# A change to a kernel

A Trainium2 kernel in Tile for eight cores. Each change is traced through the code before it is run; then its result is given, and at the end why.

## The inputs

From the reference program:

~~~python
D_MODEL = 1024
BATCH = 1
SEQ = 1024
DEPTH = 1
D_CONV = 512
CONV_K = 3
N_HEADS = 8
HEAD_DIM = 64
D_ATTN = N_HEADS * HEAD_DIM
N_IDX_HEADS = 8
IDX_DIM = 64
TOPK_MAX = 256
Q_BLOCK = 128
N_BUCKETS = 32
MAX_EXACT = 16
MAX_DISTANCE = 128
D_FF = -(-8 * D_MODEL // (3 * 256)) * 256
EPS = 1e-6
PROJ_SIZES = (
    D_CONV, D_CONV, D_CONV,
    D_ATTN, HEAD_DIM, HEAD_DIM,
    N_IDX_HEADS * IDX_DIM, IDX_DIM,
    N_IDX_HEADS,
    D_MODEL, D_MODEL,
)
N_PROJ = int(sum(PROJ_SIZES))
PROJ_SPLITS = [int(v) for v in np.cumsum(PROJ_SIZES)[:-1]]
DEPTH_2 = 2
N_A = DEPTH_2 // 2
N_B = DEPTH_2 - N_A
EXPAND = 2
A_WIDTH = EXPAND * D_MODEL
POOL_WINDOWS = (2, 4, 8, 16)
N_POOL_GROUPS = len(POOL_WINDOWS)
GROUP_WIDTH = A_WIDTH // N_POOL_GROUPS
N_HEADS_2 = D_MODEL // HEAD_DIM
N_KV_HEADS = max(1, N_HEADS_2 // 8)
GQA_GROUPS = N_HEADS_2 // N_KV_HEADS
B_WIDTH = N_HEADS_2 * HEAD_DIM
WINDOW = 128
BLOCK = 128
NEG_INF = -1e30
_drawn_inputs = setup_float32
def setup_float32(seed=0):
    out = dict(first_inputs(seed))
    for name, value in second_inputs(seed + 1).items():
        if name != "x":
            out[name + "_2"] = value
    return out
def setup_float32(seed=0):
    import zlib
    import numpy as np
    out = dict(_drawn_inputs(seed))
    spreads = {}
    factors = {'b_gate': 8.0,
     'g_ffn': 4.18,
     'g_final': 2.687,
     'norm_g_2': 4.14,
     'ada_b_2': 3.817,
     'a_scale_2': 3.036,
     'kv_norm_g_2': 8.0,
     'kv_ada_b_2': 8.0,
     'b_sinks_2': 37.023,
     'rel_bias_2': 3.197}
    for name, (base, spread) in spreads.items():
        noise = np.random.default_rng([zlib.crc32(name.encode()), seed]).standard_normal(out[name].shape)
        drawn = base * np.exp(spread * noise) if base else spread * noise
        out[name] = __import__('jax').numpy.asarray(drawn.astype(out[name].dtype))
    for name, factor in factors.items():
        out[name] = (out[name] * factor).astype(out[name].dtype)
    return out
def setup_inputs():
    return {k: jnp.asarray(v).astype(jnp.bfloat16) for k, v in setup_float32(0).items()}
~~~

## The kernel

This version passes the check below. Parts that the changes do not touch are left out, as marked.

~~~python
import math
import numpy as np
import ml_dtypes
import concourse.bass as bass
from concourse import mybir
from concourse.replica_groups import get_cc_xor_peer_info
BF = mybir.dt.bfloat16
F32 = mybir.dt.float32
H16 = mybir.dt.float16
AF = mybir.ActivationFunctionType
ALU = mybir.AluOpType
AX = mybir.AxisListType
P = 128
NEG = -1e30
ALL = ("core_a", "core_b", "hbm")
GROUPS = [list(range(8))]
def input_shard_spec():
    return {
        "x": (None, ALL, None),
        "ada_w_2": (None, None, ALL),
        "ada_b_2": (None, ALL),
        "kv_ada_w_2": (None, ALL),
        "kv_ada_b_2": (ALL,),
        "w_ffn_gate": (None, None, "hbm"),
        "w_ffn_up": (None, None, "hbm"),
        "w_ffn_down": (None, "hbm", None),
    }
def _bucket(n):
    n = np.maximum(n, 0)
    large = 16 + (np.log(np.maximum(n, 1).astype(np.float32) / np.float32(16))
                  / np.float32(math.log(8)) * np.float32(16)).astype(np.int32)
    return np.where(n < 16, n, np.minimum(large, 31)).astype(np.int64)
C_CM, C_FLAG, C_W = 0, 1024, 1036
C_BAND, C_BANDH = 0, 512
# ... lines 35 to 84 left out
N_BIS = 12
RING = 9
def kernel(tc, ins, outs):
# ... lines 88 to 95 left out
    with ExitStack() as es:
        sb = es.enter_context(tc.sbuf_pool(name="sb", bufs=1))
        wp = es.enter_context(tc.sbuf_pool(name="wp", bufs=RING))
        tmp = es.enter_context(tc.sbuf_pool(name="tmp", bufs=2))
        ps = es.enter_context(tc.psum_pool(name="ps", bufs=4))
        ps2 = es.enter_context(tc.psum_pool(name="ps2", bufs=2))
        dp = es.enter_context(tc.tile_pool(name="dp", bufs=1, space=bass.MemoryType.DRAM))
        uid = [0]
        def nm(s):
            uid[0] += 1
            return f"{s}_{uid[0]}"
        cur = [sb]
        def S(shape, dt=BF, name="t", tag=None, bufs=None):
            return cur[0].tile(shape, dt, name=nm(name), tag=tag or nm(name), bufs=bufs)
        def G(shape, dt=BF, name="t"):
            return sb.tile(shape, dt, name=nm(name), tag=nm(name))
        def T(shape, dt=BF, tag="t", bufs=None):
            return tmp.tile(shape, dt, name=nm(tag), tag=tag, bufs=bufs)
        def PS(shape, dt=F32):
            return ps.tile(shape, dt, name=nm("ps"), tag="ps")
        def PS2(shape=(P, 1024), dt=F32):
            return ps2.tile(list(shape), dt, name=nm("ps2"), tag="ps2")
        DEP = mybir.DependencyInfo(mybir.DependencyClass.Sync, mybir.DependencyReason.DATA)
        NOSYNC = mybir.DependencyInfo(mybir.DependencyClass.NoSync, mybir.DependencyReason.DATA)
        issued = []
        hold = []
        def wdma(out, in_):
            d = nc.sync.dma_start(out=out, in_=in_)
            if len(issued) >= 2:
                tc.add_manual_dep(d.ins, issued[-2].ins.name, DEP, reason="two loads in flight")
            while hold:
                tc.add_manual_dep(d.ins, getattr(hold[-1], 'ins', hold.pop()).name, DEP, reason="exchange first")
            issued.append(d)
        def W8(src2d, c0, n=512, k0=0, nk=8):
            t = wp.tile([P, nk, n], BF, name=nm("w"), tag="w")
            wdma(t[:], src2d.rearrange("(k p) f -> p k f", p=P)[:, k0:k0 + nk, c0:c0 + n])
            return t
        def W4(src2d, k0, nk=4):
            t = wp.tile([P, nk, 1024], BF, name=nm("w"), tag="w")
            wdma(t[:], src2d.rearrange("(k p) f -> p k f", p=P)[:, k0:k0 + nk, :])
            return t
        mm = nc.tensor.matmul
        V = nc.vector
        xs = G([P, 1024], BF, "xs")
        nc.sync.dma_start(out=xs[:], in_=ins["x"][0])
        st16 = G([P, 2 * P], H16, "st16")
        nc.scalar.dma_start(out=st16[:], in_=stat16[:, :])
        id16, flip16 = st16[:, 0:P], st16[:, P:2 * P]
        V1 = G([16, P], BF, "V1")
        nc.scalar.dma_start(out=V1[0:8, :], in_=ins["g_mix"][:, :].flatten().rearrange("(a p) -> a p", p=P))
        warm = G([P, 1], F32, "warm")
        V.memset(warm[:], 0.0)
        nc.scalar.activation(warm[:], warm[:], AF.Exp)
        wz16 = G([P, 512], H16, "wz16")
        V.memset(wz16[:], 0.0)
        def keep_warm(n):
            t = PS([P, 512])
            for _ in range(n):
                mm(t[:], lhsT=wz16[:, 0:P], rhs=wz16[:], start=True, stop=True)
        keep_warm(16)
        w_in = ins["w_in"][0]
        wv_ = w_in.rearrange("(k p) f -> p k f", p=P)
        w_kv1 = wp.tile([P, 8, 200], BF, name=nm("w"), tag="w")
        wdma(w_kv1[:, :, 128:200], wv_[:, :, 2688:2760])
        w_iq = W8(w_in, 2176)
        wdma(w_kv1[:, :, 0:128], wv_[:, :, 2048:2176])
        w_q = W8(w_in, 1536)
        st = G([P, 2 * P + 768], BF, "st")
        nc.sync.dma_start(out=st[:], in_=stat_tab[:, :])
        ident, flip = st[:, 0:P], st[:, P:2 * P]
        nc.sync.dma_start(out=V1[8:16, :], in_=ins["c_2"][:, :].flatten().rearrange("(a p) -> a p", p=P))
        rows = [("b_gate", ins["b_gate"], 16), ("conv_w", ins["conv_w"][0], 12),
                ("g_ffn", ins["g_ffn"], 8), ("norm_g_2", ins["norm_g_2"], 16), ("a_scale_2", ins["a_scale_2"], 16),
                ("kv_norm_g_2", ins["kv_norm_g_2"], 8), ("g_final", ins["g_final"], 8), ("final_g_2", ins["final_g_2"], 8)]
        V2 = G([92, P], BF, "V2")
# ... lines 171 to 192 left out
        VT = G([P, 92], F32, "VT")
        def vec(name, k, n=1):
            return VT[:, off[name] + k:off[name] + k + n]
        off["g_mix"], off["c_2"] = 76, 84
        ph = ExitStack()
        cur[0] = ph.enter_context(tc.sbuf_pool(name="p1", bufs=1))
        def newton(v):
            r = S([P, 1], F32, "rstd")
            w = S([P, 1], F32, "rw")
            it = S([P, 1], mybir.dt.int32, "ri")
            V.tensor_scalar(it[:], v.bitcast(mybir.dt.int32), 1, None, ALU.logical_shift_right)
            V.tensor_scalar(r[:].bitcast(mybir.dt.int32), it[:], -1.0, 1597463007.0, ALU.mult, ALU.add)
            for c in (3.0, 12.0):
                V.scalar_tensor_tensor(w[:], r[:], v, r[:], ALU.mult, ALU.mult)
                V.scalar_tensor_tensor(r[:], w[:], -c, r[:], ALU.add, ALU.mult)
            return r
        def sumsq(aps, accs):
            for a, c in zip(aps, accs):
                j = T([P, a.shape[-1]], BF, "junk")
                nc.scalar.activation(j[:], a, AF.Square, scale=0.5, accum_out=c)
        def rstd_halves(aps):
            ss = S([P, 2], F32, "ss")
            sumsq(aps, [ss[:, 0:1], ss[:, 1:2]])
            return rstd_of(ss)
        def rstd_of(ss):
            v = S([P, 1], F32, "rv")
            V.tensor_scalar(v[:], ss[:, 0:1], ss[:, 1:2], 256e-6, ALU.add, ALU.add)
            return newton(v[:])
        def halves(t):
            return [t[:, 0:512], t[:, 512:1024]]
        def cast16(src):
            xn = T([P, 1024], H16, "xn")
            for a, b in zip(halves(xn), halves(src)):
                V.tensor_copy(a, b)
            return xn
        def scaleT(xn, r):
            dg = T([P, P], H16, "dg")
            V.tensor_scalar(dg[:], id16, r[:], None, ALU.mult)
            ta, tb, tc_ = PS([P, 4, P]), PS([P, 1, P]), PS([P, 3, P])
            for k in (0, 1, 2, 3, 5, 6, 7, 4):
                t = ta[:, k, :] if k < 4 else tb[:, 0, :] if k == 4 else tc_[:, k - 5, :]
                mm(t, lhsT=xn[:, k * P:(k + 1) * P], rhs=dg[:], start=True, stop=True)
            return ta, tb, tc_
        def transpose8(src_bf):
            tp = PS([P, 8, P], H16)
            for k in range(8):
                nc.tensor.transpose(tp[:, k, :], src_bf[:, k * P:(k + 1) * P], id16)
            return tp
        def gT(tp, name, out):
            ta, tb, tc_ = tp
            V.tensor_tensor(out[:, 0:4, :], ta[:], vec(name, 0, 4).unsqueeze(2).to_broadcast([P, 4, P]), ALU.mult)
            for k in range(5, 8):
                nc.scalar.activation(out[:, k, :], tc_[:, k - 5, :], AF.Copy, scale=vec(name, k))
            V.tensor_scalar(out[:, 4, :], tb[:, 0, :], vec(name, 4), None, ALU.mult)
        def modT(tp, A, B, out):
            ta, tb, tc_ = tp
            for k in range(4):
                V.tensor_scalar(out[:, k, :], ta[:, k, :], A[:, k:k + 1], B[:, k:k + 1], ALU.mult, ALU.add)
            for k in (5, 6, 7, 4):
                t = tb[:, 0, :] if k == 4 else tc_[:, k - 5, :]
                nc.scalar.activation(out[:, k, :], t, AF.Identity, bias=B[:, k:k + 1], scale=A[:, k:k + 1])
        v1p = PS([P, 8])
        mm(v1p[:], lhsT=V1[0:8, :], rhs=st16[0:8, 0:8], start=True, stop=True)
        nc.scalar.activation(VT[:, 76:84], v1p[:], AF.Copy)
        xs16 = cast16(xs)
        rstd = rstd_halves(halves(xs))
        hT = S([P, 8, P], H16, "hT")
        gT(scaleT(xs16, rstd), "g_mix", hT)
        def dup(c):
            wd = T([P, 8, 2, 64], H16, "wd")
            V.tensor_copy(wd[:], w_kv1[:, :, c:c + 64].unsqueeze(2).to_broadcast([P, 8, 2, 64]))
            return wd
        def proj_dup(dst, wd):
            for k in range(8):
                mm(dst, lhsT=wd[:, k, :, :].rearrange("p a b -> p (a b)"), rhs=hT[:, k, :], start=k == 0, stop=k == 7)
        trig = [None]
        def gather(src, f, tag=None):
            ev = S([P, 8, f], H16, "ev", tag)
            with tc.collective(replica_groups=GROUPS, shared_outs=[ev[:]], sems=1) as cc:
                (recv,) = cc.sems
                cc.remote_dma_broadcast_einops(ev[:], src, remote_sem=recv, repeat="R p f -> S p R f")
                trig[0] = cc.last_trigger
                cc.wait_inc(recv, 16, acquire=[ev[:]])
            return ev
        def exchange(parts):
            with tc.collective(replica_groups=GROUPS, shared_outs=[d for d, _ in parts], sems=len(parts),
                               alternate_barrier_sems=True) as cc:
                for arm in tc.SwitchCoreId([mybir.EngineType.Pool], n=128):
                    pi = get_cc_xor_peer_info(arm.logical, 1, node_id_4=arm.node_id_4)
                    for sem, (d, s_) in zip(cc.sems, parts):
                        cc.remote_dma(d, s_, remote_sem=sem, pid=pi.peer_pid, routing_id=pi.peer_routing_id,
                                      dma_engine_mask=pi.peer_dma_mask)
                    n = pi.peer_dma_mask.bit_count()
                for sem, (d, _) in zip(cc.sems, parts):
                    cc.wait_inc(sem, n, acquire=[d])
        pik = S([P, P], H16, "pik")
        kk = PS([P, P])
        proj_dup(kk[:], dup(128))
        V.tensor_copy(pik[:], kk[:])
        ev_ik = gather(pik[:], P)
        hold.append(trig[0])
        trig_ik = trig[0]
        vw = PS([P, 72])
        for k in range(8):
            mm(vw[:, 64:72], lhsT=hT[:, k, :], rhs=w_kv1[:, k, 192:200], start=k == 0, stop=k == 7)
        iws = S([P, 8], F32, "iws")
        V.tensor_copy(iws[:], vw[:, 64:72])
        diw = S([P, 8, P], H16, "diw")
        for h in range(8):
            V.tensor_scalar(diw[:, h, :], id16, iws[:, h:h + 1], None, ALU.mult)
        iqT = S([P, 8, P], H16, "iqT")
        qT = S([P, 8, P], H16, "qT")
        nc.gpsimd.memset(iqT[:], 0.0)
        nc.gpsimd.memset(qT[:], 0.0)
        def projT(dst, w, sc):
            pq = PS([P, 4, P])
            for i in range(4):
                for k in range(8):
                    mm(pq[:, i, :], lhsT=w[:, k, i * P:(i + 1) * P], rhs=hT[:, k, :], start=k == 0, stop=k == 7)
            for b in range(2):
                pr = slice(b * 64, b * 64 + 64)
                d = dst[pr].rearrange("p (a b) f -> p b a f", b=2)[:, b]
                if b or dst is qT:
                    nc.scalar.activation(d, pq[pr], AF.Copy, scale=sc)
                else:
                    V.tensor_scalar(d, pq[pr], sc, None, ALU.mult)
        projT(iqT, w_iq, 1.0)
        pkv = S([P, 192], H16, "pkv")
        kk2 = PS([P, P])
        proj_dup(kk2[:], dup(0))
        vw2 = PS([P, 64])
        for k in range(8):
            mm(vw2[:], lhsT=hT[:, k, :], rhs=w_kv1[:, k, 64:128], start=k == 0, stop=k == 7)
        nc.scalar.activation(pkv[:, 0:P], kk2[:], AF.Copy)
        nc.scalar.activation(pkv[:, P:192], vw2[:], AF.Copy)
        ev_kv = gather(pkv[:], 192)
        projT(qT, w_q, 0.125)
        cvp = PS([P, 8])
        mm(cvp[:], lhsT=V1[0:16, :], rhs=st16[0:16, 8:16], start=True, stop=True)
        nc.scalar.activation(VT[:, 84:92], cvp[:], AF.Copy)
        csT = S([P, 8], H16, "csT")
        th = S([P, 8], F32, "th")
        cv = vec("c_2", 0, 8)
        nc.scalar.activation(th[:], cv, AF.Tanh, scale=0.5)
        nc.gpsimd.tensor_scalar(th[:], th[:], 1.0, 0.5, ALU.add, ALU.mult)
        nc.gpsimd.tensor_tensor(csT[:], th[:], cv, ALU.mult)
        v2p = PS([P, 76])
        mm(v2p[:], lhsT=V2[0:76, :], rhs=st16[0:76, 0:76], start=True, stop=True)
        nc.scalar.activation(VT[:, 0:76], v2p[:], AF.Copy)
        dcw = S([P, 12, P], H16, "dcw")
        for i in range(12):
            nc.gpsimd.tensor_scalar(dcw[:, i, :], id16, vec("conv_w", i), None, ALU.mult)
        rot_ik = S([P, 8, P], H16, "rot_ik")
        rot_kv = S([P, 8, 192], H16, "rot_kv")
        for j in range(8):
            idx = (pid + (j + 1)) % 8
            V.tensor_copy(rot_ik[:, j, :], ev_ik[:, bass.ds(idx, 1), :].rearrange("p a f -> p (a f)"))
        for j in range(8):
# ... lines 351 to 354 left out
        tc.add_manual_dep(d.ins, trig_ik.ins.name, DEP, reason="exchange first")
        sc_ps = PS2()
        s_sb = S([P, 1024], F32, "s_sb", "sbuf0", 1)
        ext = S([P, 4], F32, "ext")
        dpb, rlb = {}, {}
        def s_qk(i):
            hf, h = i // 8, i % 8
            pr = slice((h % 2) * 64, (h % 2) * 64 + 64)
            dpb[i] = PS([P, 512])
            mm(dpb[i][:], lhsT=iqT[:, h, :], rhs=rot_ik[:, hf * 4:(hf + 1) * 4, :], start=True, stop=True)
        def s_relu(i):
            rl = rlb[i] = T([P, 512], H16, "rl", 4)
            if i and (i % 2 == 0 or i in (11, 13)):
                nc.scalar.activation(rl[:], dpb.pop(i)[:], AF.Relu)
            else:
                V.tensor_scalar(rl[:], dpb.pop(i)[:], 0.0, None, ALU.max)
        def s_sum(i):
            hf, h = i // 8, i % 8
            cs = slice(hf * 512, (hf + 1) * 512)
            mm(sc_ps[:, cs], lhsT=diw[:, h, :], rhs=rlb.pop(i)[:], start=h == 0, stop=h == 7)
        def s_ext(hf):
            cs = slice(hf * 512, (hf + 1) * 512)
            V.tensor_tensor_reduce(s_sb[:, cs], sc_ps[:, cs], cm[:, cs], 1.0, -3e38, ALU.add, ALU.max, ext[:, hf:hf + 1])
            V.tensor_reduce(ext[:, 2 + hf:3 + hf], sc_ps[:, cs], AX.X, ALU.min)
        with tc.manual_schedule(engines={mybir.EngineType.PE, mybir.EngineType.DVE, mybir.EngineType.Activation}):
# ... lines 380 to 382 left out
                    s_relu(i)
                if i >= 3:
                    s_sum(i - 3)
                if i == 11:
                    s_ext(0)
            s_ext(1)
        r1p = PS([8, 384])
        mm(r1p[:], lhsT=rb1[:], rhs=st[0:32, 256:640], start=True, stop=True)
        r2p = PS([16, 384])
        mm(r2p[:], lhsT=rb2[:], rhs=st[0:33, 640:1024], start=True, stop=True)
        R1 = S([8, 384], H16, "R1")
        nc.scalar.activation(R1[:], r1p[:], AF.Copy)
        R2 = S([16, 384], BF, "R2")
        nc.scalar.activation(R2[:], r2p[:], AF.Copy)
        R1d = dp.tile([8, 384], H16, name="R1d", tag="R1d")
        R2d = dp.tile([16, 384], BF, name="R2d", tag="R2d")
# ... lines 399 to 403 left out
        hi = S([P, 1], F32, "hi")
        lo = S([P, 1], F32, "lo")
        V.tensor_tensor(hi[:], ext[:, 0:1], ext[:, 1:2], ALU.max)
        V.tensor_tensor(lo[:], ext[:, 2:3], ext[:, 3:4], ALU.min)
        nrm = S([P, 1], F32, "nrm")
        V.tensor_scalar(nrm[:], hi[:], lo[:], 1e-30, ALU.subtract, ALU.max)
        V.reciprocal(nrm[:], nrm[:])
        nb = S([P, 1], F32, "nb")
        V.scalar_tensor_tensor(nb[:], lo[:], -1.0, nrm[:], ALU.mult, ALU.mult)
        s16 = S([P, 1024], H16, "s16")
        nc.scalar.activation(s16[:], s_sb[:], AF.Relu, bias=nb[:], scale=nrm[:])
        sP = S([P, 1024], F32, "sP")
        nc.gpsimd.tensor_scalar(sP[:], s_sb[:], lo[:], -1.0, ALU.subtract, ALU.max)
        cjunk = S([P, 1024], BF, "cjunk")
        cnt = S([P, N_BIS], F32, "cnt")
        fail = S([P, N_BIS], F32, "fail")
        chi = S([P, 1], F32, "chi")
# ... lines 421 to 423 left out
        for i in range(N_BIS):
            step = 2.0 ** -(i + 2)
            c = cnt[:, i:i + 1]
            V.tensor_scalar(cjunk[:], s16[:], mid[:], None, ALU.is_ge, ALU.add, accum_out=c)
            V.tensor_scalar(inc[:], c, 255.5, 2.0 * step, ALU.is_ge, ALU.mult)
            V.scalar_tensor_tensor(mid[:], inc[:], 0.0 if i == N_BIS - 1 else -step, mid[:], ALU.add, ALU.add)
# ... lines 430 to 433 left out
        V.tensor_scalar(fail[:], cnt[:], 255.5, None, ALU.is_lt)
        V.tensor_tensor_reduce(fail[:], cnt[:], fail[:], 1.0, 248.0, ALU.mult, ALU.max, chi[:])
        j8 = S([P, 8], F32, "j8")
        thr = S([P, 1], F32, "thr")
        V.scalar_tensor_tensor(j8[:], flags[:, 4:12], chi[:], m8[:], ALU.is_equal, ALU.mult, accum_out=thr[:])
        V.tensor_scalar(thr[:], thr[:], flags[:, 1:2], flags[:, 2:3], ALU.mult, ALU.add)
        am = S([P, 1024], BF, "am")
        V.tensor_scalar(am[:], sP[:], thr[:], NEG, ALU.is_lt, ALU.mult)
        wc = [W8(w_in, 512 * i) for i in range(3)]
        pcv = []
        for i in range(3):
            pc = PS([P, 4, P])
            for j in range(4):
                for k in range(8):
                    mm(pc[:, j, :], lhsT=wc[i][:, k, j * P:(j + 1) * P], rhs=hT[:, k, :], start=k == 0, stop=k == 7)
            pcv.append(pc)
            if i == 0:
                cb = S([P, 4, P], F32, "cb")
                nc.scalar.activation(cb[:], pc[:], AF.Copy)
            if i == 1:
                cc_sb = S([P, 4, P], F32, "cc_sb")
                nc.scalar.activation(cc_sb[:], pc[:], AF.Copy)
        uT = S([P, 4, P + 2], H16, "uT")
        cx_sb = T([P, 4, P], F32, "mb")
        nc.scalar.activation(cx_sb[:], pcv[2][:], AF.Copy)
        nc.gpsimd.tensor_tensor(uT[:, :, 2:P + 2], cc_sb[:], cx_sb[:], ALU.mult)
        uh = S([P, 4, 2], H16, "uh")
# ... lines 461 to 463 left out
        nc.gpsimd.tensor_scalar(uT[:, :, 0:2],
                                evh[:, bass.ds(pidx, 1), :].rearrange("p a (c b) -> p (a c) b", b=2),
                                flags[:, 0:1], None, ALU.mult)
        hbg = S([P, 16], F32, "hbg")
        nc.gpsimd.tensor_scalar(hbg[:], vec("b_gate", 0, 16), 0.5, None, ALU.mult)
        gth = S([P, 16, P], H16, "gth")
        for q4 in range(4):
            wg = W8(w_in, 2760 + 512 * q4)
            pg = PS([P, 4, P])
            for j in range(4):
                for k in range(8):
                    mm_last = mm(pg[:, j, :], lhsT=wg[:, k, j * P:(j + 1) * P], rhs=hT[:, k, :], start=k == 0, stop=k == 7)
            last_gate = mm_last
            for j in range(4):
                c = q4 * 4 + j
                nc.scalar.activation(gth[:, c, :], pg[:, j, :], AF.Tanh, bias=hbg[:, c:c + 1], scale=0.5)
        mrgA = S([P, 8, P], F32, "mrgA")
        yaT = S([P, 4, P], H16, "yaT")
# ... lines 482 to 485 left out
        ADA = ((ins["ada_w_2"][0], 0, 384), (ins["ada_w_2"][1], 384, 384), (ins["kv_ada_w_2"][:, :], 768, 256))
        def conv_out():
            yc = PS([P, 4, P])
            for j in range(4):
                for kk_ in range(3):
                    mm(yc[:, j, :], lhsT=dcw[:, kk_ * 4 + j, :], rhs=uT[:, j, kk_:kk_ + P], start=kk_ == 0, stop=kk_ == 2)
            yc_sb = T([P, 4, P], F32, "mb")
            nc.scalar.activation(yc_sb[:], yc[:], AF.Copy)
            nc.gpsimd.tensor_tensor(yaT[:], yc_sb[:], cb[:], ALU.mult)
        def branch_a(hf):
            pa = PS([P, 4, P])
            for j in range(4):
                for k in range(4):
                    mm(pa[:, j, :], lhsT=wba[:, k, (hf * 4 + j) * P:(hf * 4 + j + 1) * P], rhs=yaT[:, k, :],
                       start=k == 0, stop=k == 3)
            pa_sb = T([P, 4, P], F32, "sg")
            nc.scalar.activation(pa_sb[:], pa[:], AF.Copy)
            mA = mrgA[:, hf * 4:(hf + 1) * 4, :]
            nc.gpsimd.tensor_tensor(mA, gth[:, hf * 4:(hf + 1) * 4, :], pa_sb[:], ALU.mult)
            nc.gpsimd.tensor_tensor(mA, mA, pa_sb[:], ALU.add)
        def ada_out():
            ard = dp.tile([1, 1024], F32, name="ard", tag="ard")
            aal = dp.tile([8, 1024], F32, name="aal", tag="aal")
            nc.gpsimd.dma_start(out=ard[:], in_=arow[:])
            from concourse.kernels.custom_comms.mesh import tile_mesh_allgather_device
            tile_mesh_allgather_device(tc, aal[:], ard[:], replica_groups=GROUPS)
            return aal
# ... lines 513 to 520 left out
        def qk(h):
            pr = slice((h % 2) * 64, (h % 2) * 64 + 64)
            lg = lgs[h] = PS2()
            mm(lg[:, 0:512], lhsT=qT[:, h, :], rhs=rot_kv[:, 0:4, 0:P], start=True, stop=True)
            mm(lg[:, 512:1024], lhsT=qT[:, h, :], rhs=rot_kv[:, 4:8, 0:P], start=True, stop=False)
            mm(lg[:, 768:1024], lhsT=flip16, rhs=F1[:, h, :], start=False, stop=True)
        def soft(h):
            ls = T([P, 1024], F32, "ls")
            V.tensor_tensor_reduce(ls[:], lgs.pop(h)[:], am[:], -1.0, 3e38, ALU.add, ALU.min, nmx[:, h:h + 1])
            pe = pes[h] = T([P, 1024], H16, "pe")
            nc.scalar.activation(pe[:], ls[:], AF.Exp, bias=nmx[:, h:h + 1], scale=-1.0, accum_out=esum[:, h:h + 1])
        def turn(h):
            tp = transpose8(pes.pop(h))
            pT = pTs[h] = T([P, 8, P], H16, "pT")
            V.tensor_copy(pT[:], tp[:])
        def pv(h):
            pT = pTs.pop(h)
            for j in range(8):
                mm(o_ps[:, h, :], lhsT=pT[:, j, :], rhs=rot_kv[:, j, P:192], start=j == 0, stop=j == 7)
            V.reciprocal(rs[:, h:h + 1], esum[:, h:h + 1])
            nc.scalar.activation(at[:, h * 64:(h + 1) * 64], o_ps[:, h, :], AF.Copy, scale=rs[:, h:h + 1])
        def pair(k):
            atp = PS([P, P], H16)
            nc.tensor.transpose(atp[:], at[:, k * P:(k + 1) * P], id16)
            V.tensor_copy(atT[:, k, :], atp[:])
        def ada(u):
            i, k = u // 8, u % 8
            src, c0, n = ADA[i]
            if k == 0:
                was[i] = W8(src, 0, n)
                pas[i] = PS([1, n])
                mm(pas[i][:], lhsT=one[:], rhs=abr[:, c0:c0 + n], start=True, stop=False)
            mm(pas[i][:], lhsT=csT[:, k:k + 1], rhs=was[i][:, k, :], start=False, stop=k == 7)
            if k == 7:
                nc.scalar.activation(arow[:, c0:c0 + n], pas[i][:], AF.Copy)
# ... lines 556 to 595 left out
        def rowmm(lhs_list, src2d, post):
            nk = len(lhs_list)
            for hf in range(2):
                ws = [W8(src2d, hf * 512, 512, k0, min(8, nk - k0)) for k0 in range(0, nk, 8)]
                po = PS([P, 512])
                for k in range(nk):
                    mm(po[:], lhsT=lhs_list[k], rhs=ws[k // 8][:, k % 8, :], start=k == 0, stop=k == nk - 1)
                post(hf, slice(hf * 512, (hf + 1) * 512), po)
# ... lines 604 to 622 left out
        h2T = S([P, 2, 8, P], H16, "h2T", "hA")
# ... lines 624 to 629 left out
        def gu(c, slots, pts):
            if c not in wgu:
                n = 512 if c < 8 else 384
                wg_, wu_ = W8(ins["w_ffn_gate"][0], P * c, n), W8(ins["w_ffn_up"][0], P * c, n)
                for i in range(n // P):
                    wgu[c + i] = (wg_, wu_, i * P)
            for w, pt in zip(wgu[c][0:2], pts):
                o0 = wgu[c][2]
                for k in range(8):
                    i = mm(pt, lhsT=w[:, k, o0:o0 + P], rhs=h2T[:, slots, k, :], start=k == 0, stop=k == 7)
                gu_done.append(i)
        def act(c, n, pg, pu):
            sg = T([P, 2, 2, P], F32, "sg")
            nc.scalar.activation(sg[:, 0:n], pg[:, 0:n], AF.Silu)
            act_done.append(V.tensor_tensor(fT[:, c:c + n], sg[:, 0:n], pu[:, 0:n], ALU.mult))
        early = [(PS([P, 2, 2, P]), PS([P, 2, 2, P])) for _ in range(2)]
        with tc.manual_schedule(engines={mybir.EngineType.PE}):
# ... lines 647 to 667 left out
        for l in range(2):
            v24 = G([P, 24], F32, "v24")
            nc.gpsimd.tensor_copy(v24[:].rearrange("p (s c) -> p s c", c=3), aT[:, :, 3 * l:3 * l + 3])
            A = G([P, 8], F32, "A")
# ... lines 672 to 679 left out
        nc.gpsimd.tensor_copy(a16[:], a64[:])
        def bcast(src, ident_, rows_, dt, name, tag=None, scale=1.0):
            g = S([P, 1024], dt, name, tag)
            n = src.shape[0]
            for hf in range(2):
                pb = PS([P, 512])
                for i in range(4):
                    r = rows_[hf * 4 + i]
                    mm(pb[:, i * P:(i + 1) * P], lhsT=ident_[0:n, r:r + 1].to_broadcast([n, P]), rhs=src[:], start=True, stop=True)
                nc.scalar.activation(g[:, hf * 512:(hf + 1) * 512], pb[:], AF.Copy, scale=scale)
            return g
        def gate_rows(l):
            return [8 * s_ + 3 * l + c for s_, c in ((5, 1), (5, 2), (6, 0), (6, 1), (6, 2), (7, 0), (7, 1), (7, 2))]
# ... lines 693 to 697 left out
        tc.add_manual_dep(d.ins, act_done[0].ins.name, DEP, reason="exchange first")
# ... lines 699 to 701 left out
        ss = S([P, 4], F32, "ss4")
        def pair_rows(lhs, src2d, nk, add, post, fin):
            snd, rcv = S([P, 1024], F32, "snd", "snd"), S([P, 1024], F32, "rcv", "rcv")
            ws = []
            with tc.manual_schedule(engines={mybir.EngineType.PE, mybir.EngineType.DVE, mybir.EngineType.Activation}):
                for slot in (1, 0):
# ... lines 708 to 718 left out
                    if slot:
                        exchange([(rcv[:, c], snd[:, c]) for c in (slice(0, 512), slice(512, 1024))])
                        for c in (slice(0, 512), slice(512, 1024)):
                            V.tensor_tensor(rcv[:, c], rcv[:, c], add[:, c], ALU.add)
                fin()
        haT = S([P, 8, P], H16, "haT", "hB")
        xb = S([P, 1024], F32, "xb", "res", 3)
        y16 = T([P, 1024], H16, "xn")
        def post_ffn(hf, cs, po, rcv):
            V.tensor_tensor(x2[:, cs], po[:], rcv[:, cs], ALU.add)
            V.tensor_tensor(y2[:, cs], x2[:, cs], gfin[:, cs], ALU.mult)
            sumsq([x2[:, cs], y2[:, cs]], [ss[:, hf:hf + 1], ss[:, 2 + hf:3 + hf]])
            V.tensor_copy(y16[:, cs], y2[:, cs])
        wide = []
        def norms():
            wide.append(bcast(a16, id16, gate_rows(0), H16, "gate", "gate"))
            wide.append(bcast(V2, ident, [off["final_g_2"] + i for i in range(8)], BF, "ffin"))
            keep_warm(11)
            va = S([P, 1], F32, "va")
            V.tensor_scalar(va[:], ss[:, 0:1], ss[:, 1:2], 256e-6, ALU.add, ALU.add)
            vg = S([P, 1], F32, "vg")
            V.tensor_tensor(vg[:], ss[:, 2:3], ss[:, 3:4], ALU.add)
            V.scalar_tensor_tensor(vg[:], va[:], 1e-6, vg[:], ALU.mult, ALU.add)
            rab = newton(vg[:])
            modT(scaleT(y16, rab), sA[0], sh[0], haT)
            ra = newton(va[:])
            nc.gpsimd.tensor_scalar(xb[:], y2[:], ra[:], None, ALU.mult)
        pair_rows(lambda k, slot: fT[:, k, slot, :], ins["w_ffn_down"][0], 11, x1, post_ffn, norms)
        gate0, ffin = wide
        wa_in = ins["a_w_in_2"][0]
        u = S([P, 2048], H16, "u", "m0")
        for q4 in range(4):
            w = W8(wa_in, 512 * q4)
            pu = PS([P, 512])
            for k in range(8):
                mm(pu[:], lhsT=haT[:, k, :], rhs=w[:, k, :], start=k == 0, stop=k == 7)
            V.tensor_copy(u[:, q4 * 512:(q4 + 1) * 512], pu[:])
        hal = S([P, 2048], H16, "hal", "m1")
        with tc.collective(replica_groups=GROUPS, shared_outs=[hal[:]], sems=1) as cc:
            (recv,) = cc.sems
            cc.remote_dma_broadcast_einops(hal[:], u[112:128, :], remote_sem=recv, repeat="R p f -> S (R p) f")
            cc.wait_inc(recv, 16, acquire=[hal[:]])
        szT = S([P, 16, P], H16, "szT", "m2")
        for q4 in range(4):
            w = W8(wa_in, 2048 + 512 * q4)
            pz = PS([P, 4, P])
            for j in range(4):
                for k in range(8):
                    mm(pz[:, j, :], lhsT=w[:, k, j * P:(j + 1) * P], rhs=haT[:, k, :], start=k == 0, stop=k == 7)
            nc.scalar.activation(szT[:, q4 * 4:(q4 + 1) * 4, :], pz[:], AF.Silu)
        nc.scalar.activation(warm[:], szT[:, 15, 0:1], AF.Exp)
        pT = S([P, 16, P], H16, "poolT", "m3")
        mAT = S([P, 16, P], H16, "mAT", "fT")
        for g in range(4):
            pp = PS([P, 4, P])
            for j in range(4):
                c = (g * 4 + j) * P
                mm(pp[:, j, :], lhsT=u[:, c:c + P], rhs=ct16[:, C_BAND + g * P:C_BAND + (g + 1) * P], start=True, stop=False)
                mm(pp[:, j, :], lhsT=hal[:, c:c + P], rhs=ct16[:, C_BANDH + g * P:C_BANDH + (g + 1) * P], start=False, stop=True)
            V.tensor_copy(pT[:, g * 4:(g + 1) * 4, :], pp[:])
        for g in range(4):
            if g % 2 == 0:
                wg_ = wp.tile([P, 8, 512], BF, name=nm("w"), tag="w")
# ... lines 782 to 791 left out
        def post_pool(hf, cs, po):
            t3 = T([P, 512], F32, "sg")
            V.tensor_tensor(t3[:], po[:], gate0[:, cs], ALU.mult)
            V.tensor_tensor(x3[:, cs], t3[:], xb[:, cs], ALU.add)
            sumsq([x3[:, cs]], [ss3[:, hf:hf + 1]])
            V.tensor_copy(x316[:, cs], x3[:, cs])
        ss3 = S([P, 2], F32, "ss3")
        hkT = S([P, 8, P], H16, "hkT", "hA")
        hbT = S([P, 8, P], H16, "hbT", "hB")
        x316 = T([P, 1024], H16, "xn")
        with tc.manual_schedule(engines={mybir.EngineType.PE, mybir.EngineType.DVE, mybir.EngineType.Activation}):
            rowmm([mAT[:, k, :] for k in range(16)], ins["a_w_out_2"][0], post_pool)
            gate1 = bcast(a16, id16, gate_rows(1), H16, "gate", "gate", 0.5)
            keep_warm(12)
            rc = rstd_of(ss3)
            tp = scaleT(x316, rc)
            modT(tp, Akv, vkv, hkT)
            modT(tp, sA[1], sh[1], hbT)
        wkv = W8(ins["w_kv_2"][:, :], 0, 256)
        wkd = S([P, 8, 2, 2, 64], H16, "wkd", "m1")
        for kv in range(2):
            V.tensor_copy(wkd[:, :, kv, :, :], wkv[:, :, kv * 64:(kv + 1) * 64].unsqueeze(2).to_broadcast([P, 8, 2, 64]))
        pk = PS([P, 3, P])
        for kv in range(2):
            for k in range(8):
                mm(pk[:, kv, :], lhsT=wkd[:, k, kv, :, :].rearrange("p a b -> p (a b)"), rhs=hkT[:, k, :],
                   start=k == 0, stop=k == 7)
        for k in range(8):
            mm(pk[:, 2, :], lhsT=hkT[:, k, :], rhs=wkv[:, k, P:256], start=k == 0, stop=k == 7)
        pay2 = S([P, 3, P], H16, "pay2")
        V.tensor_copy(pay2[:], pk[:])
        ev2 = gather(pay2[:].rearrange("p a b -> p (a b)"), 384, "fT")
        cat = S([P, 3, 2, P], H16, "cat")
        nc.gpsimd.tensor_copy(cat[:, :, 1, :], pay2[:])
        V.tensor_copy(cat[:, :, 0, :], ev2[:, bass.ds(pidx, 1), :].rearrange("p o (a b) -> p (o a) b", a=3))
        wb = ins["b_w_in_2"][0]
        qbT = S([P, 8, P], H16, "qbT", "m2")
        for hf in range(2):
            w = W8(wb, hf * 512)
            pq = PS([P, 4, P])
            for j in range(4):
                for k in range(8):
                    mm(pq[:, j, :], lhsT=w[:, k, j * P:(j + 1) * P], rhs=hbT[:, k, :], start=k == 0, stop=k == 7)
            nc.scalar.activation(qbT[:, hf * 4:(hf + 1) * 4, :], pq[:], AF.Copy, scale=0.125)
        zr = S([P, 1024], F32, "zr", "m0")
        wz = [W8(wb, 1024 + hf * 512) for hf in range(2)]
        pzs = {}
        def b_z(u):
            hf, k = u // 8, u % 8
            if k == 0:
                pzs[hf] = PS([P, 512])
            pz = pzs[hf]
            mm(pz[:], lhsT=hbT[:, k, :], rhs=wz[hf][:, k, :], start=k == 0, stop=k == 7)
            if k == 7:
                cs = slice(hf * 512, (hf + 1) * 512)
                thz = T([P, 512], F32, "sg")
                nc.scalar.activation(thz[:], pz[:], AF.Tanh, scale=0.5)
                return lambda: V.scalar_tensor_tensor(zr[:, cs], thz[:], 1.0, pz[:], ALU.add, ALU.mult)
# ... lines 850 to 862 left out
        def bank16(i, half):
            return tp_all[:, i].rearrange("p a b c -> p (a b c)").bitcast(H16)[:, half * 512:half * 512 + 512]
        def head(un):
            kv, i = un // 4, un % 4
            return kv, kv * 8 + (i // 2) * 4 + i % 2, slice(un * 2, un * 2 + 2)
        def b_qk(un):
            kv, h0, _ = head(un)
            lg = lgb[un] = PS([P, 2, 256])
            mm(lg[:], lhsT=flip, rhs=F2[:, h0:h0 + 3:2, :], start=True, stop=False)
            pr = slice((un % 2) * 64, (un % 2) * 64 + 64)
            for i in range(2):
                mm(lg[:, i, :], lhsT=qbT[pr, h0 // 2 + i, :], rhs=cat[pr, kv, :, :], start=False, stop=i == 1)
        def b_soft(un):
            _, _, hs = head(un)
            lg = lgb.pop(un)
            V.tensor_reduce(mx[:, hs], lg[:], AX.X, ALU.max, negate=True)
            V.tensor_tensor(mx[:, hs], mx[:, hs], nsn[:, hs], ALU.min)
            pe = peb[un] = T([P, 2, 256], H16, "pe")
            for i in range(2):
                c = un * 2 + i
                nc.scalar.activation(pe[:, i, :], lg[:, i, :], AF.Exp, bias=mx[:, c:c + 1], accum_out=es2[:, c:c + 1])
        def b_turn(un):
            pe = peb.pop(un)
            tpp = bank16(un % 2, 0).rearrange("p (a b c) -> p a b c", a=2, b=2)
            for i in range(2):
                for blk in range(2):
                    nc.tensor.transpose(tpp[:, i, blk, :], pe[:, i, blk * P:(blk + 1) * P], id16)
            pT2 = ptb[un] = T([P, 2, 2, P], H16, "pT")
            V.tensor_copy(pT2[:], tpp)
        def b_pv(un):
            kv, h0, _ = head(un)
            pT2 = ptb.pop(un)
            for i in range(2):
                for blk in range(2):
                    mm(ov_all[:, h0 + 2 * i, :], lhsT=pT2[:, i, blk, :], rhs=cat[:, 2, blk, kv * 64:(kv + 1) * 64],
                       start=blk == 0, stop=blk == 1)
        def b_den(kv, e):
            hs = slice(kv * 8, kv * 8 + 8)
            e.tensor_tensor(den[:, hs], snf[:, hs], mx[:, hs], ALU.add)
            nc.scalar.activation(den[:, hs], den[:, hs], AF.Exp)
            e.tensor_tensor(den[:, hs], es2[:, hs], den[:, hs], ALU.add)
        def b_zr(kv, e):
            cs = slice(kv * 512, (kv + 1) * 512)
            hs = slice(kv * 8, kv * 8 + 8)
            rden = S([P, 8], F32, "rden")
            V.reciprocal(rden[:].rearrange("p (g i b) -> p g b i", b=2, i=2),
                         den[:, hs].rearrange("p (g b i) -> p g b i", b=2, i=2))
            z8 = zr[:, cs].rearrange("p (h d) -> p h d", h=8)
            e.tensor_tensor(z8, z8, rden[:].unsqueeze(2).to_broadcast([P, 8, 64]), ALU.mult)
        def b_out(kv):
            on16 = T([P, 512], H16, "on16")
            V.tensor_tensor(on16[:].rearrange("p (h d) -> p h d", h=8), ov_all[:, kv * 8:kv * 8 + 8, :],
                            zr[:, kv * 512:(kv + 1) * 512].rearrange("p (h d) -> p h d", h=8), ALU.mult)
            return on16
        def b_outT(kv, on16):
            otp = bank16(kv, 1).rearrange("p (a b) -> p a b", a=4)
            for k in range(4):
                nc.tensor.transpose(otp[:, k, :], on16[:, k * P:(k + 1) * P], id16)
            V.tensor_copy(onT[:, kv * 4:kv * 4 + 4, :], otp)
        wob, pob = [], []
        def b_wout(kv):
            for hf in range(2):
                if kv == 0:
                    wob.append(W8(ins["b_w_out_2"][0], hf * 512))
                    pob.append(PS([P, 512]))
                for k in range(kv * 4, kv * 4 + 4):
                    mm(pob[hf][:], lhsT=onT[:, k, :], rhs=wob[hf][:, k, :], start=k == 0, stop=k == 7)
        hold.append(trig[0])
        with tc.manual_schedule(engines={mybir.EngineType.PE, mybir.EngineType.DVE, mybir.EngineType.Activation}):
# ... lines 932 to 936 left out
            for un in range(8):
# ... lines 938 to 946 left out
                if un == 4:
                    b_den(0, nc.gpsimd)
                if un == 5:
                    b_zr(0, nc.gpsimd)
                if un + 3 < 8:
                    b_qk(un + 3)
                b_pv(un)
                if un in (3, 5):
                    todo.pop(0)()
                if un == 6:
                    b_den(1, nc.gpsimd)
                    on16s[0] = b_out(0)
            b_outT(0, on16s[0])
# ... lines 960 to 980 left out
        ev3 = [wp.tile([P, 7, 512], BF, name=nm("w"), tag="w") for _ in range(2)]
# ... lines 982 to 1002 left out
~~~

## The check

Each version is built for the chip and then run in the instruction-level simulator with its race detector on. The run must end, and the outputs must be finite and agree with the reference within bounds. A version can fail by a data race, a semaphore race, a deadlock, NaN or inf, wrong values, a read of memory that it has not written, or a refusal by the build. The simulator fills memory that was never written with NaN and refuses most reads of bytes that still belong to an earlier tile. Tile gives a tile its slot at its first write; tiles of one tag take their slots in the order in which the code first writes them, while other ready work may be reordered; a deadlock over slots is found when the kernel is built.

## Change 1, to the kernel above

~~~diff
--- before.py
+++ after.py
@@ -101,6 +101,7 @@
         ps2 = es.enter_context(tc.psum_pool(name="ps2", bufs=2))
         dp = es.enter_context(tc.tile_pool(name="dp", bufs=1, space=bass.MemoryType.DRAM))
         uid = [0]
+        KO = (0, 5, 1, 6, 2, 7, 3, 4)
         def nm(s):
             uid[0] += 1
             return f"{s}_{uid[0]}"
@@ -152,7 +153,7 @@
             t = PS([P, 512])
             for _ in range(n):
                 mm(t[:], lhsT=wz16[:, 0:P], rhs=wz16[:], start=True, stop=True)
-        keep_warm(16)
+        keep_warm(14)
         w_in = ins["w_in"][0]
         wv_ = w_in.rearrange("(k p) f -> p k f", p=P)
         w_kv1 = wp.tile([P, 8, 200], BF, name=nm("w"), tag="w")
@@ -263,8 +264,8 @@
             V.tensor_copy(wd[:], w_kv1[:, :, c:c + 64].unsqueeze(2).to_broadcast([P, 8, 2, 64]))
             return wd
         def proj_dup(dst, wd):
-            for k in range(8):
-                mm(dst, lhsT=wd[:, k, :, :].rearrange("p a b -> p (a b)"), rhs=hT[:, k, :], start=k == 0, stop=k == 7)
+            for k in KO:
+                mm(dst, lhsT=wd[:, k, :, :].rearrange("p a b -> p (a b)"), rhs=hT[:, k, :], start=k == KO[0], stop=k == KO[-1])
         trig = [None]
         def gather(src, f, tag=None):
             ev = S([P, 8, f], H16, "ev", tag)
@@ -293,8 +294,8 @@
         hold.append(trig[0])
         trig_ik = trig[0]
         vw = PS([P, 72])
-        for k in range(8):
-            mm(vw[:, 64:72], lhsT=hT[:, k, :], rhs=w_kv1[:, k, 192:200], start=k == 0, stop=k == 7)
+        for k in KO:
+            mm(vw[:, 64:72], lhsT=hT[:, k, :], rhs=w_kv1[:, k, 192:200], start=k == KO[0], stop=k == KO[-1])
         iws = S([P, 8], F32, "iws")
         V.tensor_copy(iws[:], vw[:, 64:72])
         diw = S([P, 8, P], H16, "diw")
@@ -307,8 +308,8 @@
         def projT(dst, w, sc):
             pq = PS([P, 4, P])
             for i in range(4):
-                for k in range(8):
-                    mm(pq[:, i, :], lhsT=w[:, k, i * P:(i + 1) * P], rhs=hT[:, k, :], start=k == 0, stop=k == 7)
+                for k in KO:
+                    mm(pq[:, i, :], lhsT=w[:, k, i * P:(i + 1) * P], rhs=hT[:, k, :], start=k == KO[0], stop=k == KO[-1])
             for b in range(2):
                 pr = slice(b * 64, b * 64 + 64)
                 d = dst[pr].rearrange("p (a b) f -> p b a f", b=2)[:, b]
@@ -321,27 +322,12 @@
         kk2 = PS([P, P])
         proj_dup(kk2[:], dup(0))
         vw2 = PS([P, 64])
-        for k in range(8):
-            mm(vw2[:], lhsT=hT[:, k, :], rhs=w_kv1[:, k, 64:128], start=k == 0, stop=k == 7)
+        for k in KO:
+            mm(vw2[:], lhsT=hT[:, k, :], rhs=w_kv1[:, k, 64:128], start=k == KO[0], stop=k == KO[-1])
         nc.scalar.activation(pkv[:, 0:P], kk2[:], AF.Copy)
         nc.scalar.activation(pkv[:, P:192], vw2[:], AF.Copy)
         ev_kv = gather(pkv[:], 192)
         projT(qT, w_q, 0.125)
-        cvp = PS([P, 8])
-        mm(cvp[:], lhsT=V1[0:16, :], rhs=st16[0:16, 8:16], start=True, stop=True)
-        nc.scalar.activation(VT[:, 84:92], cvp[:], AF.Copy)
-        csT = S([P, 8], H16, "csT")
-        th = S([P, 8], F32, "th")
-        cv = vec("c_2", 0, 8)
-        nc.scalar.activation(th[:], cv, AF.Tanh, scale=0.5)
-        nc.gpsimd.tensor_scalar(th[:], th[:], 1.0, 0.5, ALU.add, ALU.mult)
-        nc.gpsimd.tensor_tensor(csT[:], th[:], cv, ALU.mult)
-        v2p = PS([P, 76])
-        mm(v2p[:], lhsT=V2[0:76, :], rhs=st16[0:76, 0:76], start=True, stop=True)
-        nc.scalar.activation(VT[:, 0:76], v2p[:], AF.Copy)
-        dcw = S([P, 12, P], H16, "dcw")
-        for i in range(12):
-            nc.gpsimd.tensor_scalar(dcw[:, i, :], id16, vec("conv_w", i), None, ALU.mult)
         rot_ik = S([P, 8, P], H16, "rot_ik")
         rot_kv = S([P, 8, 192], H16, "rot_kv")
         for j in range(8):
@@ -386,6 +372,21 @@
                 if i == 11:
                     s_ext(0)
             s_ext(1)
+        cvp = PS([P, 8])
+        mm(cvp[:], lhsT=V1[0:16, :], rhs=st16[0:16, 8:16], start=True, stop=True)
+        nc.scalar.activation(VT[:, 84:92], cvp[:], AF.Copy)
+        csT = S([P, 8], H16, "csT")
+        th = S([P, 8], F32, "th")
+        cv = vec("c_2", 0, 8)
+        nc.scalar.activation(th[:], cv, AF.Tanh, scale=0.5)
+        nc.gpsimd.tensor_scalar(th[:], th[:], 1.0, 0.5, ALU.add, ALU.mult)
+        nc.gpsimd.tensor_tensor(csT[:], th[:], cv, ALU.mult)
+        v2p = PS([P, 76])
+        mm(v2p[:], lhsT=V2[0:76, :], rhs=st16[0:76, 0:76], start=True, stop=True)
+        nc.scalar.activation(VT[:, 0:76], v2p[:], AF.Copy)
+        dcw = S([P, 12, P], H16, "dcw")
+        for i in range(12):
+            nc.gpsimd.tensor_scalar(dcw[:, i, :], id16, vec("conv_w", i), None, ALU.mult)
         r1p = PS([8, 384])
         mm(r1p[:], lhsT=rb1[:], rhs=st[0:32, 256:640], start=True, stop=True)
         r2p = PS([16, 384])
@@ -411,7 +412,8 @@
         nb = S([P, 1], F32, "nb")
         V.scalar_tensor_tensor(nb[:], lo[:], -1.0, nrm[:], ALU.mult, ALU.mult)
         s16 = S([P, 1024], H16, "s16")
-        nc.scalar.activation(s16[:], s_sb[:], AF.Relu, bias=nb[:], scale=nrm[:])
+        nc.scalar.activation(s16[:, 0:512], s_sb[:, 0:512], AF.Identity, bias=nb[:], scale=nrm[:])
+        V.tensor_scalar(s16[:, 512:1024], s_sb[:, 512:1024], lo[:], nrm[:], ALU.subtract, ALU.mult)
         sP = S([P, 1024], F32, "sP")
         nc.gpsimd.tensor_scalar(sP[:], s_sb[:], lo[:], -1.0, ALU.subtract, ALU.max)
         cjunk = S([P, 1024], BF, "cjunk")
@@ -444,8 +446,8 @@
         for i in range(3):
             pc = PS([P, 4, P])
             for j in range(4):
-                for k in range(8):
-                    mm(pc[:, j, :], lhsT=wc[i][:, k, j * P:(j + 1) * P], rhs=hT[:, k, :], start=k == 0, stop=k == 7)
+                for k in KO:
+                    mm(pc[:, j, :], lhsT=wc[i][:, k, j * P:(j + 1) * P], rhs=hT[:, k, :], start=k == KO[0], stop=k == KO[-1])
             pcv.append(pc)
             if i == 0:
                 cb = S([P, 4, P], F32, "cb")
@@ -471,8 +473,8 @@
             wg = W8(w_in, 2760 + 512 * q4)
             pg = PS([P, 4, P])
             for j in range(4):
-                for k in range(8):
-                    mm_last = mm(pg[:, j, :], lhsT=wg[:, k, j * P:(j + 1) * P], rhs=hT[:, k, :], start=k == 0, stop=k == 7)
+                for k in KO:
+                    mm_last = mm(pg[:, j, :], lhsT=wg[:, k, j * P:(j + 1) * P], rhs=hT[:, k, :], start=k == KO[0], stop=k == KO[-1])
             last_gate = mm_last
             for j in range(4):
                 c = q4 * 4 + j
@@ -635,8 +637,8 @@
                     wgu[c + i] = (wg_, wu_, i * P)
             for w, pt in zip(wgu[c][0:2], pts):
                 o0 = wgu[c][2]
-                for k in range(8):
-                    i = mm(pt, lhsT=w[:, k, o0:o0 + P], rhs=h2T[:, slots, k, :], start=k == 0, stop=k == 7)
+                for k in KO:
+                    i = mm(pt, lhsT=w[:, k, o0:o0 + P], rhs=h2T[:, slots, k, :], start=k == KO[0], stop=k == KO[-1])
                 gu_done.append(i)
         def act(c, n, pg, pu):
             sg = T([P, 2, 2, P], F32, "sg")
@@ -731,9 +733,9 @@
             V.tensor_copy(y16[:, cs], y2[:, cs])
         wide = []
         def norms():
+            keep_warm(5)
             wide.append(bcast(a16, id16, gate_rows(0), H16, "gate", "gate"))
             wide.append(bcast(V2, ident, [off["final_g_2"] + i for i in range(8)], BF, "ffin"))
-            keep_warm(11)
             va = S([P, 1], F32, "va")
             V.tensor_scalar(va[:], ss[:, 0:1], ss[:, 1:2], 256e-6, ALU.add, ALU.add)
             vg = S([P, 1], F32, "vg")
@@ -750,8 +752,8 @@
         for q4 in range(4):
             w = W8(wa_in, 512 * q4)
             pu = PS([P, 512])
-            for k in range(8):
-                mm(pu[:], lhsT=haT[:, k, :], rhs=w[:, k, :], start=k == 0, stop=k == 7)
+            for k in KO:
+                mm(pu[:], lhsT=haT[:, k, :], rhs=w[:, k, :], start=k == KO[0], stop=k == KO[-1])
             V.tensor_copy(u[:, q4 * 512:(q4 + 1) * 512], pu[:])
         hal = S([P, 2048], H16, "hal", "m1")
         with tc.collective(replica_groups=GROUPS, shared_outs=[hal[:]], sems=1) as cc:
@@ -763,8 +765,8 @@
             w = W8(wa_in, 2048 + 512 * q4)
             pz = PS([P, 4, P])
             for j in range(4):
-                for k in range(8):
-                    mm(pz[:, j, :], lhsT=w[:, k, j * P:(j + 1) * P], rhs=haT[:, k, :], start=k == 0, stop=k == 7)
+                for k in KO:
+                    mm(pz[:, j, :], lhsT=w[:, k, j * P:(j + 1) * P], rhs=haT[:, k, :], start=k == KO[0], stop=k == KO[-1])
             nc.scalar.activation(szT[:, q4 * 4:(q4 + 1) * 4, :], pz[:], AF.Silu)
         nc.scalar.activation(warm[:], szT[:, 15, 0:1], AF.Exp)
         pT = S([P, 16, P], H16, "poolT", "m3")
@@ -813,11 +815,11 @@
             V.tensor_copy(wkd[:, :, kv, :, :], wkv[:, :, kv * 64:(kv + 1) * 64].unsqueeze(2).to_broadcast([P, 8, 2, 64]))
         pk = PS([P, 3, P])
         for kv in range(2):
-            for k in range(8):
+            for k in KO:
                 mm(pk[:, kv, :], lhsT=wkd[:, k, kv, :, :].rearrange("p a b -> p (a b)"), rhs=hkT[:, k, :],
-                   start=k == 0, stop=k == 7)
-        for k in range(8):
-            mm(pk[:, 2, :], lhsT=hkT[:, k, :], rhs=wkv[:, k, P:256], start=k == 0, stop=k == 7)
+                   start=k == KO[0], stop=k == KO[-1])
+        for k in KO:
+            mm(pk[:, 2, :], lhsT=hkT[:, k, :], rhs=wkv[:, k, P:256], start=k == KO[0], stop=k == KO[-1])
         pay2 = S([P, 3, P], H16, "pay2")
         V.tensor_copy(pay2[:], pk[:])
         ev2 = gather(pay2[:].rearrange("p a b -> p (a b)"), 384, "fT")
@@ -830,8 +832,8 @@
             w = W8(wb, hf * 512)
             pq = PS([P, 4, P])
             for j in range(4):
-                for k in range(8):
-                    mm(pq[:, j, :], lhsT=w[:, k, j * P:(j + 1) * P], rhs=hbT[:, k, :], start=k == 0, stop=k == 7)
+                for k in KO:
+                    mm(pq[:, j, :], lhsT=w[:, k, j * P:(j + 1) * P], rhs=hbT[:, k, :], start=k == KO[0], stop=k == KO[-1])
             nc.scalar.activation(qbT[:, hf * 4:(hf + 1) * 4, :], pq[:], AF.Copy, scale=0.125)
         zr = S([P, 1024], F32, "zr", "m0")
         wz = [W8(wb, 1024 + hf * 512) for hf in range(2)]
~~~

### Trace

1. The hunks:
- A tuple `KO = (0, 5, 1, 6, 2, 7, 3, 4)` is added.
- `keep_warm(16)` becomes `keep_warm(14)`, on one `ps` tile.
- `proj_dup`, `vw`, `projT` and `vw2` loop over `KO`, with `start=k == KO[0], stop=k == KO[-1]`.
- The `cvp`, `csT`, `v2p`, `VT` and `dcw` block moves below the scoring schedule.
- `s16` was one ScalarE `Relu`. Columns 0:512 become a ScalarE `Identity`, and columns 512:1024 a VectorE subtract and multiply.
- `pc`, `pg`, `gu`, the `u` projection, `pz`, `pk` and `pq` loop over `KO`.
- In `norms`, `keep_warm(11)` after the two `bcast` calls becomes `keep_warm(5)` before them.

2. `KO`. The entries are 0,5,1,6,2,7,3,4: eight values, each of 0..7 once. First trip k=0 has start true. A middle trip, k=6, has both flags false. The last trip, k=4, has stop true. Both operands use the same k, as in `lhsT=wd[:, k, ...]`, `rhs=hT[:, k, :]`, so the sum has the same eight terms. `KO` is defined before `proj_dup` and its siblings, in the same scope, and no printed line rebinds it.

3. Does the reordering disturb accumulation bits? The Trainium skill's PSUM page says that the group's first matmul clears the bits of its bank and quadrants, and that later matmuls add where the bit is set. In `projT`, `pq[:, i, :]` finishes all eight k before i advances, so the clear by group i+1 hits a finished sum. The same nesting holds in `pc`, `pg`, `pz` and `pk` (columns 0, 1, then 2). In `gu`, one `pt` gets all its eight before the next. The old start at k==0 is also `KO[0]`, but the old stop at k==7 would have come sixth; it is now k==4, the last issued. No group is left open.

4. Does any loop over `KO` read a slice that is not yet written? `gT` writes `out[:, 0:4]`, then 5, 6, 7 on ScalarE and 4 on VectorE. Matmul 2 of the new order reads `hT[:, 5, :]`, which is written by `nc.scalar.activation(out[:, k, :], ...)`. All writes precede the readers in program order and Tile tracks them. `modT` gives `haT`, `hkT` and `hbT` all eight slices likewise. `h2T` is written in lines left out, ahead of the `gu` calls, and its indices stay within 0..7.

5. `keep_warm`. `mm(t[:], lhsT=wz16[:, 0:P], rhs=wz16[:], start=True, stop=True)` writes a tile that nobody reads. Fewer trips alter no data.

6. The move inside `norms`. Could the slot order of `ps` (4 slots) close a cycle under the manual schedule? The old order of PS tiles at `fin` is four `pb` (two per `bcast`), then the warm tile, then three from `scaleT`. The new order is warm, four `pb`, then three. The warm tile is freed by its own last matmul and needs no other engine. Each `pb` is freed by the activation that follows it. The earlier tiles come from `pair_rows`, partly left out; their readers, `post_ffn` among them, are written before `fin()`. A tile that needs only PE to be freed adds no wait on later work. No cycle appears in the printed lines.

7. The moved block: who reads its products in between? It writes `VT[:, 84:92]`, `VT[:, 0:76]`, `th`, `csT` and `dcw`. The printed code between the old and new places holds the `rot_ik` copies, `s_qk`, `s_relu`, `s_sum` and `s_ext`. They read `ev_ik`, `rot_ik`, `iqT`, `dpb`, `diw`, `rlb`, `sc_ps` and `cm`. None calls `vec`. Lines 351 to 354 and 380 to 382 are left out, so nothing is claimed of them.

8. Later readers of the block. `vec("b_gate", 0, 16)` at `hbg`, `dcw` in `conv_out`, and `csT` in `ada` all come after the new place. Within the block `cvp` still precedes `th` and `v2p` precedes `dcw`. `vec("g_mix", ...)` in the first `gT` reads `VT[:, 76:84]`, written by the unmoved `v1p` copy. Every read still follows its write.

9. Slots for the moved tiles. `cvp` and `v2p` now follow the sixteen `dpb` tiles and precede `r1p` and `r2p`. Each `dpb` is released by its `s_sum` partner's `s_relu`, more exactly by the `s_relu(i)` that pops it. Both new occupants are read by the next ScalarE line. With four slots this cannot lock. The operands are unchanged, and the gpsimd operands `th`, `cv` and `id16` are in SBUF.

10. `s16`, legality. The line `V.tensor_scalar(s16[:, 512:1024], s_sb[:, 512:1024], lo[:], nrm[:], ALU.subtract, ALU.mult)` has two fp32 `[P, 1]` scalars of one dtype, with input and output in SBUF. Both are written above: `lo` by `ALU.min`, `nrm` by `V.reciprocal`. The two writes cover 0:512 and 512:1024, that is all 1024 columns that the bisection reads.

11. `s16`, arithmetic on live entries. The ScalarE form is s·nrm + (−lo·nrm), the VectorE form is (s−lo)·nrm. They differ only in rounding. `lo` is the minimum of `sc_ps` over both halves, before the mask is added, so an unmasked entry gives a value at or above about 0, and at most 1, since `hi` is the largest masked sum. For these entries the old `Relu` did almost nothing.

12. What then did `Relu` clamp? `V.tensor_tensor_reduce(s_sb[:, cs], sc_ps[:, cs], cm[:, cs], 1.0, -3e38, ALU.add, ALU.max, ...)` stores score plus `cm` in fp32. `cm` is filled from `_core_table`, which is left out, so its exact constant is not seen. The printed signs are `NEG = -1e30`, the starting value −3e38 for the maximum, and the clamp `nc.gpsimd.tensor_scalar(sP[:], s_sb[:], lo[:], -1.0, ALU.subtract, ALU.max)`, which only matters for entries below `lo`. The input shards give each core 128 of 1024 rows, so on most cores some columns lie in the future.

13. Run one masked entry with −1e30, taking hi − lo = 10 as an example: nrm = 0.1. Old: Relu(−1e29) = 0, stored as fp16 0. New on ScalarE: Identity(−1e29). New on VectorE: (−1e30 − lo)·0.1 = −1e29. The destination `s16` is `H16`, whose largest finite magnitude is 65504. The stored value is −inf unless the conversion saturates; the Trainium skill does not say that it does. Only a range above about 1.5e25 would keep the quotient in fp16, which scores of this kind do not reach.

14. Would the −inf spoil the numbers? `V.tensor_scalar(cjunk[:], s16[:], mid[:], None, ALU.is_ge, ALU.add, accum_out=c)` gives 0 for −inf ≥ mid, and 0 for the old 0 against a positive mid. Counts stay finite. The final mask `am` uses `sP`, which is clamped at −1. Lines 421 to 423 and 430 to 433 are left out; they may use `s16` for `m8`. The printed selection would reach the right result, so wrong output values are not the forecast. The fault is the non-finite intermediate itself, written to `s16` and read by twelve bisection passes.

15. Weighing. The `KO` loops, the warm-up counts and the moved block close on their own lines. The unclamped conversion to fp16 is the one open place. With a mask of the size of `NEG` it makes −inf in `s16` on every schedule, before any output exists. What remains uncertain is the unseen constant in `cm`, and whether an infinity that every later comparison absorbs is refused. The forecast is infinity on the way, at the `s16` write or its first read.

Verdict before the run: it produces NaN or inf (chance of passing: 27 in 100).

### Result

The version produced NaN or inf.

~~~text
concourse.bass_interp.WorkerFailure: Worker process crashed during simulation: 1 (exit code 1), 2 (exit code 1), 3 (exit code 1), 4 (exit code 1), 5 (exit code 1), 6 (exit code 1), 7 (exit code 1), 8 (exit code 1)
Worker 1 raised bass_rust.NonfiniteError: s16_141_519 has 122816 nonfinite elements, 93.701171875%
(The other workers' errors are in this exception's `raised`, and on stderr.)
~~~

## Trying a fix

Step 13 found this fault. Worker 1's 122816 nonfinite elements of 131072 in `s16` leave 8256, the sum of 1 to 128: the visible entries of one first causal block. Both halves overflow, so each needs a clamp at zero before its fp16 store.

~~~diff
--- before.py
+++ after.py
@@ -413,6 +413,8 @@
         V.scalar_tensor_tensor(nb[:], lo[:], -1.0, nrm[:], ALU.mult, ALU.mult)
         s16 = S([P, 1024], H16, "s16")
-        nc.scalar.activation(s16[:, 0:512], s_sb[:, 0:512], AF.Identity, bias=nb[:], scale=nrm[:])
-        V.tensor_scalar(s16[:, 512:1024], s_sb[:, 512:1024], lo[:], nrm[:], ALU.subtract, ALU.mult)
+        nc.scalar.activation(s16[:, 0:512], s_sb[:, 0:512], AF.Relu, bias=nb[:], scale=nrm[:])
+        sh16 = T([P, 512], F32, "sg")
+        V.tensor_scalar(sh16[:], s_sb[:, 512:1024], lo[:], 0.0, ALU.subtract, ALU.max)
+        V.tensor_scalar(s16[:, 512:1024], sh16[:], nrm[:], None, ALU.mult)
         sP = S([P, 1024], F32, "sP")
         nc.gpsimd.tensor_scalar(sP[:], s_sb[:], lo[:], -1.0, ALU.subtract, ALU.max)
~~~

Masked entries become 0 in both halves before the fp16 store, and live ones stay near 0 to 1. The fp32 intermediate holds 512 columns, the size that tag `sg` already has, so the space total stays; its last reader is the next VectorE line, so its slot comes free. Left are the two halves' slightly different rounding near the 256th score, and a second fault in lines left out around the moved block. Both weigh little. Chance of passing: 84 in 100.

The patched version passed the check.

The run confirms that a clamp at zero in both halves lets the check pass; the patched version was not run on a chip. The patch cures the fault, because 0 is now stored where infinity was. It gives up `AF.Identity` on columns 0:512 and adds one VectorE instruction; the split between engines stays. The passing run also met the `KO` loops, warm-up counts and moved block, but no run tested each alone.

## Why change 1 failed

The deciding rule is the check's own: a stored nonfinite value fails the version once a comparison or arithmetic instruction reads it as a float, even where every such reader would absorb it. fp16's range makes it apply here. Before the change `AF.Relu` protected the line, since it clamped a masked entry to 0 within the same instruction that wrote the `H16` tile.

On a chip only the checker objects, as far as the printed code shows: the comparison `ALU.is_ge` with a positive `mid` counts -inf as 0, just as it did the clamped 0, and `am` is built from `sP`. Some lines near the bisection are left out.

The trace in hindsight. The forecast was right, by the true cause. Step 13 decided it, with step 12 naming the constant and the entries at stake. The result settles the doubts of steps 12, 13 and 15: the unseen `cm` constant is large enough, the conversion did not saturate in the simulator, and an infinity that later comparisons absorb is still refused.

One count in step 12 is too low: "on most cores some columns lie in the future". With a causal mask it is all eight: even the last 128 rows have 128 · 127 / 2 = 8128 masked entries. All eight workers crashed, which agrees, though the error of worker 1 is the one printed.

Steps 12 and 14 rested on left-out lines, the `cm` table and the use of `s16` beside the bisection; step 7 left two gaps open, and the patched version passed with the block still moved.

To carry over. When a change replaces a `Relu` or other clamp by a plain affine on data that carries an additive mask, put the masked value through the new arithmetic and compare it with the destination dtype's range, even where every later reader would absorb the infinity.
